# A change to a kernel

A Trainium2 kernel in raw Bass. Each change is traced through the code before it is run; then its result is given, and at the end why.

## The inputs

From the reference program:

~~~python
D_MODEL = 1024
BATCH = 1
SEQ = 512
DEPTH = 2
GRID_W = 64
Q_BLOCK = 128
N_BRANCHES = 4
BRANCH_WIDTH = 256
A_Q_HEADS = 4
A_KV_HEADS = 2
A_HEAD_DIM = 64
ROPE_THETA = 10000.0
SSM_HEADS = 4
SSM_HEAD_DIM = 64
SSM_GROUPS = 2
SSM_STATE = 128
SSM_CONV = 5
SSM_CHUNK = 128
DIFF_HEADS = 4
DIFF_QK_DIM = 32
DIFF_V_DIM = 64
REL_BUCKETS = 32
REL_MAX_DIST = 128
SGU_GROUPS = 4
SGU_GROUP_DIM = 64
SGU_CHUNK = 128
N_EXPERTS = 16
EC_CAPACITY = 2
D_FF_EXPERT = 1024
PLE_DIM = 256
EPS = 1e-6
IN_SIZES = (
    A_Q_HEADS * A_HEAD_DIM, A_KV_HEADS * A_HEAD_DIM, A_KV_HEADS * A_HEAD_DIM,
    SSM_HEADS * SSM_HEAD_DIM, SSM_HEADS * SSM_HEAD_DIM,
    SSM_GROUPS * SSM_STATE, SSM_GROUPS * SSM_STATE, SSM_HEADS, SSM_HEADS,
    DIFF_HEADS * 2 * DIFF_QK_DIM, DIFF_HEADS * 2 * DIFF_QK_DIM, DIFF_HEADS * DIFF_V_DIM,
    2 * SGU_GROUPS * SGU_GROUP_DIM,
)
IN_WIDTH = sum(IN_SIZES)
CONV_CH = SSM_HEADS * SSM_HEAD_DIM + 2 * SSM_GROUPS * SSM_STATE
N_MIXERS = 2
def setup_inputs(seed=0):
    out = dict(first_inputs(seed))
    for name, value in second_inputs(seed + 1).items():
        if name != "x":
            out[name + "_2"] = value
    return out
def setup_inputs(seed=0):
    import zlib
    import numpy as np
    out = dict(_drawn_inputs(seed))
    spreads = {}
    factors = {'g_qnorm': 6.839, 'g_knorm': 6.635, 'd_skip': 2.954, 'g_ple': 3.607, 'ffn_conv_b_2': 2.77}
    for name, (base, spread) in spreads.items():
        noise = np.random.default_rng([zlib.crc32(name.encode()), seed]).standard_normal(out[name].shape)
        drawn = base * np.exp(spread * noise) if base else spread * noise
        out[name] = __import__('jax').numpy.asarray(drawn.astype(out[name].dtype))
    for name, factor in factors.items():
        out[name] = (out[name] * factor).astype(out[name].dtype)
    return out
~~~

## The kernel

This version passes the check below. Parts that the changes do not touch are left out, as marked.

~~~python
import math
from contextlib import ExitStack
import concourse.bass as bass
import numpy as np
from concourse import mybir
F32 = mybir.dt.float32
F32R = mybir.dt.float32r
ALU = mybir.AluOpType
ACT = mybir.ActivationFunctionType
AXX = mybir.AxisListType.X
P = 128
S = 512
D = 1024
TB = S // P
KT = D // P
EPS = 1e-6
DEPTH = 2
NEG = -1.0e30
CQ, CKV, CZ, CX, CB, CC, CDT = 0, 256, 512, 768, 1024, 1280, 1536
CDQ, CDK, CDV, CU, CV = 1544, 1800, 2056, 2312, 2568
# ... lines 21 to 27 stand in the diff
NCOL = _n
COLS2 = {}
_n = 0
for _name, _w in (("g_att", 8), ("b_f", 1), ("g_hgrn", 8), ("lb0", 8), ("lb1", 8), ("g_onorm", 8), ("g_ffn", 16),
# ... lines 32 to 35 left out
class Signal:
# ... lines 37 to 40 left out
    def inc(self):
        self.made += 1
        return self.sem, 1
    def dma(self):
        self.made += 16
        return self.sem, 16
    def ge(self, n):
        return self.sem, self.base + n
    def own(self):
        return self.sem, self.made
class Order:
    def __init__(self, eng, done):
        self.eng, self.done = eng, done
    def __call__(self, ins):
        ins.then_inc(*self.done.inc())
        self.eng.wait_ge(self.done.sem, self.done.made)
class Signals:
# ... lines 58 to 63 left out
    def stage_end(self):
        for s in self.all.values():
            s.base = s.made
# ... lines 67 to 69 left out
            def _(sp):
                for s in self.all.values():
                    sp.sem_clear(s.sem)
# ... lines 73 to 79 left out
    sig = v.sig
# ... lines 81 to 93 left out
def norm_stage(v, g_cols, xs, ahead=None, sync=None, pool=None, small=None):
    nc, sig = v.nc, v.sig
    scaled, turned, hi_done, lo_done = sig("rows_scaled"), sig("norm_turned"), sig("norm_hi"), sig("norm_lo")
    with nc.Block() as block:
        @block.sync
        def _(sp):
            if sync:
                sync(sp)
            if ahead:
                ahead.first_loads(sp)
# ... lines 104 to 133 left out
        def _(pe):
            for kt in range(KT):
                for tb in range(TB):
                    if kt == 0:
                        pe.wait_ge(*scaled.ge(tb + 1))
                    last = pe.transpose(v.ps[kt][:, tb * P:(tb + 1) * P], xs(tb)[:, kt * P:(kt + 1) * P], v.ident[:])
                last.then_inc(*turned.inc())
    sig.stage_end()
class Tile:
    def __init__(self, srcs, groups, needs=None, pre_act=None, pre_dve=None):
        self.srcs, self.groups, self.needs, self.pre_act, self.pre_dve = srcs, groups, needs, pre_act, pre_dve
        self.elems = max(at + int(np.prod(s.shape[1:])) for at, s in srcs)
# ... lines 146 to 152 left out
        nc, sig = v.nc, v.sig
# ... lines 154 to 171 left out
    def ge(self, s, n):
        return s.sem, self.start[s] + n
    def load(self, sp, n):
        for at, src in self.tiles[n].srcs:
# ... lines 176 to 199 left out
        nc, sig = v.nc, v.sig
# ... lines 201 to 212 left out
            def _(sp):
                for n in range(self.loads_before, len(tiles)):
                    if n >= RAW:
                        sp.wait_ge(*self.ge(self.lo_made, n - RAW + 1))
                    self.load(sp, n)
# ... lines 218 to 277 left out
def w_rows(w, c0, n, k0=0, kt=KT):
    return w[k0:k0 + kt * P, c0:c0 + n].rearrange("(k p) c -> p k c", p=P)
def features_out(v, col, cols, act=None, dve=None):
    return Group([((kt * cols + col, P), h_slices(v, kt)) for kt in range(KT)], S, act, dve)
def tokens_out(v, tb, cols, n, act=None, dve=None):
# ... lines 283 to 297 left out
    def __init__(self, scores, keys, value, row, qb, bias=None, close=None, bank=0, closes=False):
        self.scores, self.keys, self.value, self.row, self.qb, self.bias, self.bank, self.closes = scores, keys, value, row, qb, bias, bank, closes
def attention_stage(v, units, n_soft, take_out, scale2=None, head_rows=None, before=None):
    nc, sig = v.nc, v.sig
    N = len(units)
# ... lines 303 to 305 left out
        def sb(name, shape):
            return ctx.enter_context(nc.sbuf_tensor(v.name(name), shape, F32))
# ... lines 308 to 317 left out
        scored, maxed, exped, normed, turned, copied, pv_done, out_taken = (
            sig("scores_ready"), sig("max_ready"), sig("exp_ready"), sig("probs_ready"), sig("probs_turned"),
            sig("turned_copied"), sig("pv_done"), sig("heads_taken"))
        row_sum, row_sb = sig("head_row_sum"), sig("head_row_ready")
        per_head = TB
        block = ctx.enter_context(nc.Block())
# ... lines 324 to 431 left out
def feature_norm_stage(v, jobs, ahead=None):
    nc, sig = v.nc, v.sig
    ctx = ExitStack()
    with ctx:
        def sb(name):
            return ctx.enter_context(nc.sbuf_tensor(v.name(name), [P, S], F32))
        nb = max(len(j[0]) for j in jobs)
        N, RS = len(jobs), 8
# ... lines 440 to 443 left out
        block = ctx.enter_context(nc.Block())
# ... lines 445 to 483 left out
        def _(pe):
            for n, (ins, outs, gains, extra, ones, width) in enumerate(jobs):
                pe.wait_ge(*squared.ge(counts[n + 1]))
                for i in range(len(ins)):
                    last = pe.matmul(v.ps[n % 8][:], ones, sq[n % 2][i][:], start=(i == 0), stop=(i == len(ins) - 1))
                last.then_inc(*summed.inc())
        @block.vector
        def _(dve):
# ... lines 492 to 499 left out
            for n, (ins, outs, gains, extra, ones, width) in enumerate(jobs):
                dve.wait_ge(*rstd.ge(n + 1))
                for i, (a, o) in enumerate(zip(ins, outs)):
                    dst = buffer(n, i) if isinstance(o, tuple) else o
                    if extra is None:
                        dve.scalar_tensor_tensor(out=dst, in0=a, scalar=gains[i], in1=rs[n % RS][:], op0=ALU.mult, op1=ALU.mult).then_inc(*out_f.inc())
                    else:
                        order(dve.scalar_tensor_tensor(out=dst, in0=a, scalar=gains[i], in1=rs[n % RS][:], op0=ALU.mult, op1=ALU.mult))
                        dve.tensor_tensor(dst, dst, extra[i], ALU.mult).then_inc(*out_f.inc())
# ... lines 509 to 514 left out
def split_stage(v, jobs, ahead=None):
    nc, sig = v.nc, v.sig
    hi_done, lo_done = sig("split_hi"), sig("split_lo")
    with nc.Block() as block:
# ... lines 519 to 521 left out
        def _(act):
            for src, hi, lo in jobs:
                act.activation(hi, src, ACT.Copy).then_inc(*hi_done.inc())
            if ahead:
                ahead.first_high(act)
        @block.vector
        def _(dve):
            for n, (src, hi, lo) in enumerate(jobs):
                dve.wait_ge(*hi_done.ge(n + 1))
                dve.tensor_tensor(lo, src, hi.bitcast(F32), ALU.subtract).then_inc(*lo_done.inc())
            if ahead:
                ahead.first_rest(dve)
    sig.stage_end()
class SmallValues:
    def __init__(self, v):
        self.v = v
        self.cols_loaded, self.prods, self.exps = v.sig("cols_loaded"), v.sig("lambda_sums"), v.sig("lambda_exps")
    def load(self, sp):
        sp.dma_start(self.v.cols[:], self.v.io["cols"][self.v.layer, :, :].rearrange("a p c -> p (a c)")).then_inc(*self.cols_loaded.dma())
    def act(self, act):
        v, c, prods, exps = self.v, self.v.col, self.prods, self.exps
# ... lines 543 to 549 stand in the diff
        dve.wait_ge(*self.cols_loaded.ge(16))
        lv = c("lam_vec")
        for i in range(2):
            order(dve.tensor_tensor(v.lam_tmp[:], lv[:, i * 64:i * 64 + 32], lv[:, i * 64 + 32:i * 64 + 64], ALU.mult))
            dve.tensor_reduce(v.small[:, i:i + 1], v.lam_tmp[:], AXX, ALU.add).then_inc(*prods.inc())
            dve.wait_ge(*prods.ge(i + 1))
        dve.tensor_scalar(v.gq[:], c("g_q"), 64.0 ** -0.5, None, ALU.mult)
        dve.tensor_scalar(v.gdiff[:], c("g_diff"), c("lam_init")[:, 1:2], None, ALU.mult)
    def dve_lambda(self, dve):
        v, c = self.v, self.v.col
        order = Order(dve, v.sig("dve_order"))
        dve.wait_ge(*self.exps.ge(3))
        order(dve.tensor_tensor(v.small[:, 4:5], v.small[:, 3:4], v.small[:, 2:3], ALU.subtract))
        order(dve.tensor_tensor(v.neg_lam[:], v.small[:, 4:5], c("lam_init")[:, 0:1], ALU.subtract))
def ssm_stage(v, conv, dt_rows, z, y_hi_lo):
    nc, sig = v.nc, v.sig
    xh, bt, ct = conv[0:2], conv[2:4], conv[4:6]
    c = v.col
    ctx = ExitStack()
# ... lines 569 to 708 stand in the diff
    with ctx:
        def sb(name, shape, dt=F32):
            return ctx.enter_context(nc.sbuf_tensor(v.name(name), shape, dt))
# ... lines 712 to 720 left out
        loaded, turned, copied, mixed, biased, hi_done = (sig("sgu_loaded"), sig("sgu_turned"), sig("sgu_copied"), sig("sgu_mixed"), sig("sgu_biased"), sig("sgu_hi"))
        tables, swapped, roped = sig("rope_tables_loaded"), sig("rope_swapped"), sig("rope_done")
        with nc.Block() as block:
            @block.sync
            def _(sp):
                sp.dma_start(cos[:], v.io["c_cos"]).then_inc(*tables.dma())
                sp.dma_start(sin[:], v.io["c_sin"]).then_inc(*tables.dma())
                sp.dma_start(ws[:], v.io["w_spatial_t"][layer, :, :, :].rearrange("a p g t -> p (a g) t")).then_inc(*loaded.dma())
                sp.dma_start(bs[:], v.io["b_spatial_r"][layer, :, :, :].rearrange("a p g t -> p (a g) t")).then_inc(*loaded.dma())
            @block.tensor
            def _(pe):
                for i in range(2):
                    for b in range(TB):
                        last = pe.transpose(v.ps[i][:, b * P:(b + 1) * P], vn[i][:, b * P:(b + 1) * P], v.ident[:])
                    last.then_inc(*turned.inc())
# ... lines 736 to 758 left out
            def _(pool):
                for h in range(4):
                    r = (1 - h % 2) * 64
                    pool.memset(k_pad[h][r:r + 64, :], 0.0)
# ... lines 763 to 781 left out
def relative_bias_stage(v):
    nc, sig = v.nc, v.sig
    W = 1024
    scratch = nc.dram_tensor("rel_scratch", [4, P * W], F32, kind="Internal").ap()
    ctx = ExitStack()
    with ctx:
# ... lines 788 to 791 left out
        with nc.Block() as block:
            @block.sync
            def _(sp):
# ... lines 795 to 802 left out
                for h in range(4):
                    src = scratch[h:h + 1, 127:127 + P * (W - 1)].rearrange("a (p w) -> p (a w)", w=W - 1)[:, 0:896]
# ... lines 805 to 808 left out
            def _(pe):
                pe.wait_ge(*tables.ge(32))
                for h in range(4):
                    for c in range(2):
                        pe.matmul(v.ps[2 * h + c][:], table[:, h, :], onehot[:, c * S:(c + 1) * S], start=True, stop=True).then_inc(*made.inc())
            @block.scalar
            def _(act):
                for i in range(8):
                    act.wait_ge(*made.ge(i + 1))
                    act.activation(wide[:, i // 2, (i % 2) * S:(i % 2 + 1) * S], v.ps[i][:], ACT.Copy).then_inc(*copied.inc())
            @block.vector
            def _(dve):
                dve.memset(v.eps[:], EPS)
                dve.memset(v.ones_row[:], 1.0)
    sig.stage_end()
def mixer(v):
    nc, sig, layer = v.nc, v.sig, v.layer
    w_in = v.io["w_in"][layer, :, :].rearrange("a k n -> (a k) n")
    c = v.col
    outer = ExitStack()
    with outer:
# ... lines 830 to 834 left out
        with ExitStack():
            def sb(scope, name, shape, dt=F32):
                return scopes[scope].enter_context(nc.sbuf_tensor(v.name(name), shape, dt))
            z = sb("b", "z", [P, 2, S])
            xbc = sb("b", "xbc", [P, 6, S + 4])
            dt_rows = sb("b", "dt_rows", [8, S])
# ... lines 841 to 865 left out
            tiles = [
                Tile([(0, w_rows(w_in, CQ, 256))], [features_out(v, b * P, 256, copy_to(q[:, b, :])) for b in range(2)]),
                Tile([(0, w_rows(w_in, CKV, 256))], [features_out(v, 0, 256, copy_to(k[:]))] + [
                    Group([(h_slices(v, kt, tb * P, P), (kt * 256 + P, P)) for kt in range(KT)], P, copy_to(val[:, tb, :])) for tb in range(TB)]),
                Tile([(0, w_rows(w_in, CZ, 256))], [features_out(v, b * P, 256, silu_to(z[:, b, :])) for b in range(2)]),
            ] + [
# ... lines 872 to 878 stand in the diff
                Tile([(0, w_rows(w_in, CU, 256))], [features_out(v, b * P, 256, gelu_to(uv[:, b, :])) for b in range(2)]),
                Tile([(0, w_rows(w_in, CV, 256))], [features_out(v, b * P, 256, gelu_to(uv[:, 2 + b, :])) for b in range(2)]),
            ]
            with ExitStack() as p_ctx:
# ... lines 883 to 885 left out
                def convolve(i):
                    def pre(dve):
                        dve.wait_ge(*took.ge(2 * i + 2))
                        for b in range(2):
# ... lines 890 to 893 left out
                            for j in range(1, 5):
                                ins = dve.scalar_tensor_tensor(out=acc, in0=xbc[:, k, j:j + S], scalar=cw[:, 5 * k + j:5 * k + j + 1], in1=acc, op0=ALU.mult, op1=ALU.add)
                                if j < 4:
                                    v.order(ins)
                            ins.then_inc(*conv_done.inc())
# ... lines 899 to 913 left out
            k_pad = [scopes["d"].enter_context(nc.sbuf_tensor(v.name(f"k_pad{h}"), [P, S], F32)) for h in range(4)]
            sgu_rope_stage(v, [uv[:, i, :] for i in range(4)], layer, branch(3), q, k[:], k_pad)
            with ExitStack() as c_ctx:
                o = c_ctx.enter_context(nc.sbuf_tensor(v.name("o_c"), [P, 2, S], F32))
                units = [Unit([[(dq[:, h // 2, qb * P:(qb + 1) * P], dk_pad[:, h // 2, (h % 2) * 2 + j, :], 0, S)] for j in range(2)], S,
                              lambda kb, h=h: dval[:, kb, h * 64:(h + 1) * 64], (h % 2) * 64, qb,
                              bias=v.rel[:, h, 384 - qb * P:384 - qb * P + S], closes=(h % 2 == 1 and qb == TB - 1))
# ... lines 921 to 923 left out
            with ExitStack() as a_ctx:
                o = a_ctx.enter_context(nc.sbuf_tensor(v.name("o_a"), [P, 2, S], F32))
                units = [Unit([[(q[:, h // 2, qb * P:(qb + 1) * P], k_pad[h][:], 0, S)]], S,
# ... lines 927 to 935 left out
        with ExitStack() as m_ctx:
            m_hi = m_ctx.enter_context(nc.sbuf_tensor(v.name("merged_hi"), [P, KT, S], F32R))
            m_lo = m_ctx.enter_context(nc.sbuf_tensor(v.name("merged_lo"), [P, KT, S], F32R))
            with ExitStack() as g_ctx:
                gate = [g_ctx.enter_context(nc.sbuf_tensor(v.name(f"gate{i}"), [P, S], F32)) for i in range(5)]
                acc = [g_ctx.enter_context(nc.sbuf_tensor(v.name(f"macc{i}"), [P, S], F32)) for i in range(2)]
# ... lines 942 to 966 left out
def moe(v):
    nc, sig, layer = v.nc, v.sig, v.layer
    NE, CAP = 16, 64
    NP = NE // 2
# ... lines 971 to 973 left out
        def sb(name, shape, dt=F32):
            return ctx.enter_context(nc.sbuf_tensor(v.name(name), shape, dt))
# ... lines 976 to 992 left out
        def tmp(name, shape, dt=F32):
# ... lines 994 to 1001 left out
        loaded, split_hi, split_lo, logits, nmax, exped, normed, turned, t_copied, slots, slots_turned = (
            sig("router_loaded"), sig("router_hi"), sig("router_lo"), sig("router_logits"), sig("router_max"), sig("router_exp"),
            sig("affinity_ready"), sig("affinity_turned"), sig("affinity_t_copied"), sig("slots_ready"), sig("slots_turned"))
# ... lines 1005 to 1206 left out
            def _(dve):
                vector_pick(dve, 0)
                vector_weight(dve, 0)
                vector_pair(dve, 0, False)
                with dve.Fori(1, NP - 1) as i:
                    vector_pair(dve, i, False)
                vector_pair(dve, NP - 1, True)
            @block.scalar
            def _(act):
                scalar_pick_rows(act, 0)
                scalar_pick_scatter(act, 0)
                scalar_pair(act, 0, False)
                with act.Fori(1, NP - 1) as i:
                    scalar_pair(act, i, False)
                scalar_pair(act, NP - 1, True)
# ... lines 1222 to 1233 left out
    nc, sig, layer = v.nc, v.sig, v.layer
# ... lines 1235 to 1270 left out
    nc, sig = v.nc, v.sig
# ... lines 1272 to 1277 left out
        def sb(name, dt=F32):
            return ctx.enter_context(nc.sbuf_tensor(v.name(name), [P, S], dt))
# ... lines 1280 to 1283 left out
        silued, y_done, hi_done, lo_done = sig("ffn_silu"), sig("ffn_product"), sig("ffn_hi"), sig("ffn_lo")
# ... lines 1285 to 1330 left out
        order = []
# ... lines 1332 to 1338 left out
        for kind, s in order:
# ... lines 1340 to 1348 left out
        for n, (kind, s) in enumerate(order):
# ... lines 1350 to 1355 left out
    nc, sig = v.nc, v.sig
# ... lines 1357 to 1362 left out
            def sb(name, shape, dt=F32):
                return ctx.enter_context(nc.sbuf_tensor(v.name(name), shape, dt))
# ... lines 1365 to 1405 left out
                def _(act):
                    act.wait_ge(*d_sig.ge(1))
                    act.activation(t[1][:], t[1][:], ACT.Exp, scale=-1.0).then_inc(*a_sig.inc())
                    act.wait_ge(*a_sig.ge(1))
                    act.activation(t[2][:], t[1][:], ACT.Ln, bias=v.ones_row[0:H, 0:1]).then_inc(*a_sig.inc())
# ... lines 1411 to 1423 left out
    nc, sig = v.nc, v.sig
# ... lines 1425 to 1432 left out
            def sb(name, shape, dt=F32):
                return ctx.enter_context(nc.sbuf_tensor(v.name(name), shape, dt))
# ... lines 1435 to 1439 left out
                def _(act):
                    act.wait_ge(*lbs.ge(1))
                    act.activation(lb[:, 0, :], lb[:, 0, :], ACT.Exp).then_inc(*exps.inc())
                    act.activation(lb[:, 1, :], lb[:, 1, :], ACT.Exp).then_inc(*exps.inc())
# ... lines 1444 to 1634 left out
def gained_norm_stage(v, gains, dst, store=False, loads=()):
    nc, sig = v.nc, v.sig
    with ExitStack() as ctx:
# ... lines 1638 to 1640 left out
        with nc.Block() as block:
            @block.sync
            def _(sp):
# ... lines 1644 to 1648 left out
                if store:
                    for tb in range(TB):
                        sp.wait_ge(*ready.ge(tb + 1))
                        sp.dma_start(v.out[tb * P:(tb + 1) * P, :], dst[:, tb, :]).then_inc(*stored.dma())
                    sp.wait_ge(*stored.ge(16 * TB))
            @block.scalar
            def _(act):
                mean_square_roots(v, lambda tb: xs[:, tb, :], act=act)
            @block.vector
            def _(dve):
                mean_square_roots(v, lambda tb: xs[:, tb, :], dve=dve)
                dve.wait_ge(*loaded.ge(16))
                for tb in range(TB):
                    dve.scalar_tensor_tensor(out=dst[:, tb, :], in0=v.x[:, tb, :], scalar=v.rstd[:, tb:tb + 1], in1=g[:],
                                             op0=ALU.mult, op1=ALU.mult).then_inc(*ready.inc())
    sig.stage_end()
def program(nc, io, out, parts="mefhg"):
    v = Env()
    v.nc, v.io, v.out = nc, io, out
# ... lines 1668 to 1673 left out
    with ctx:
        v.sig = Signals(nc, ctx)
        def sb(n, shape, dt=F32):
            return ctx.enter_context(nc.sbuf_tensor(n, shape, dt))
        v.ps = [ctx.enter_context(nc.psum_tensor(f"bank{i}", [P, S], F32)) for i in range(8)]
        v.x = sb("x", [P, TB, D])
        v.h_hi, v.h_lo = sb("h_hi", [P, KT, S], F32R), sb("h_lo", [P, KT, S], F32R)
        v.ident, v.blk64, v.ones, v.rot, v.mask = (sb(n, [P, P]) for n in ("identity", "ones_by_64", "ones", "rope_swap", "causal_mask"))
        v.tri = sb("triangles", [P, 2, P])
        v.iota64, v.ones_row, v.eps = sb("iota64", [P, 64]), sb("ones_row", [P, S]), sb("eps", [P, 1])
# ... lines 1684 to 1687 left out
        first = ExitStack()
        with first:
            def sb1(n, shape):
# ... lines 1691 to 1697 stand in the diff
            with nc.Fori(0, DEPTH) as layer:
                v.layer, v.layer_at = bass.ds(layer, 1), layer
                v.small_values = SmallValues(v)
# ... lines 1701 to 1703 left out
                        def _(sp):
                            v.small_values.load(sp)
                            sp.wait_ge(*v.small_values.cols_loaded.ge(16))
# ... lines 1707 to 1714 left out
        v.cols = sb("cols_second", [P, NCOL2])
# ... lines 1716 to 1727 left out
def shape_constants():
    i = np.arange(P)
    t = np.arange(S)
    f32 = np.float32
# ... lines 1732 to 1737 stand in the diff
    rot = np.zeros((P, P))
    for base in range(0, P, 32):
        for j in range(16):
# ... lines 1741 to 1754 left out
def laid_out(inp):
    f32 = np.float32
    L = DEPTH
    io = {}
    for n in ("w_in", "w_branch", "w_branch_gate", "w_out", "w_router", "w_exp_gate", "w_exp_up", "w_exp_down", "w_ple_gate", "w_ple",
              "att_w_in_2", "att_w_out_2", "hgrn_w_in_2", "hgrn_w_out_2", "ffn_w_up_2", "ffn_w_down_2"):
        io[n] = inp[n]
# ... lines 1762 to 1771 left out
    cols = np.zeros((L, P, NCOL), f32)
    def put(n, a):
        at, wd = COLS[n]
        cols[:, :a.shape[1], at:at + wd] = a
# ... lines 1776 to 1778 left out
    put("g_q", np.tile(inp["g_qnorm"], (1, 2))[:, :, None])
    put("g_k", np.tile(inp["g_knorm"], (1, 2))[:, :, None])
    put("conv_w", np.transpose(inp["conv_w"].reshape(L, 5, 6, P), (0, 3, 2, 1)).reshape(L, P, 30))
    put("conv_b", by_block(inp["conv_b"]))
    put("d_skip", by_block(np.repeat(inp["d_skip"], 64, axis=1)))
    put("g_ssm", by_block(inp["g_ssm"]))
# ... lines 1785 to 1791 stand in the diff
    put("lam_init", np.repeat(np.stack([init, 1.0 - init], 1)[:, None, :].astype(f32), P, axis=1))
    io["cols"] = cols
    cols2 = np.zeros((P, NCOL2), f32)
    def put2(n, a):
        at, wd = COLS2[n]
# ... lines 1797 to 1808 left out
def kernel(**inputs):
# ... lines 1810 to 1813 left out
    io = {n: nc.dram_tensor(f"in_{n}", a.shape, mybir.dt.from_np(a.dtype), kind="ExternalInput").ap() for n, a in data.items()}
# ... lines 1815 to 1818 left out
~~~

## The check

Each version is built for the chip and then run in the instruction-level simulator with its race detector on. The run must end, and the outputs must be finite and agree with the reference within bounds. A version can fail by a data race, a semaphore race, a deadlock, NaN or inf, wrong values, a read of memory that it has not written, or a refusal by the build. The simulator fills memory that was never written with NaN and refuses most reads of bytes that still belong to an earlier tile.

## Change 1, to the kernel above

~~~diff
--- before.py
+++ after.py
@@ -21,7 +21,7 @@
 COLS = {}
 _n = 0
 for _name, _w in (("g_mix", 8), ("g_moe", 8), ("g_ple", 8), ("g_q", 1), ("g_k", 1), ("conv_w", 30), ("conv_b", 6),
-                  ("d_skip", 2), ("g_ssm", 2), ("g_diff", 1), ("g_sgu", 2), ("dt_bias", 1), ("a_log", 1),
+                  ("d_skip", 2), ("g_ssm", 2), ("g_diff", 1), ("g_sgu", 2), ("dt_bias", 1), ("a_log", 8),
                   ("lam_vec", 128), ("lam_init", 2)):
     COLS[_name] = (_n, _w)
     _n += _w
@@ -543,7 +543,7 @@
         act.wait_ge(*prods.ge(2))
         act.activation(v.small[:, 2:3], v.small[:, 0:1], ACT.Exp).then_inc(*exps.inc())
         act.activation(v.small[:, 3:4], v.small[:, 1:2], ACT.Exp).then_inc(*exps.inc())
-        act.activation(v.expa[0:8, :], c("a_log")[0:8, :], ACT.Exp).then_inc(*exps.inc())
+        act.activation(v.expa[:], c("a_log"), ACT.Exp).then_inc(*exps.inc())
     def dve_sums(self, dve):
         v, c, prods = self.v, self.v.col, self.prods
         order = Order(dve, v.sig("dve_order"))
@@ -569,140 +569,233 @@
     with ctx:
         def sb(name, shape, dt=F32):
             return ctx.enter_context(nc.sbuf_tensor(v.name(name), shape, dt))
-        dt = sb("dt", [P, S])
-        dta = sb("dta", [P, S])
-        tmp = [sb(f"dt_tmp{i}", [8, S]) for i in range(3)]
-        sums = [[sb(f"sums{d}{b}", [P, S]) for b in range(TB)] for d in range(2)]
-        cols = sb("sum_cols", [P, 3, TB, 8])
-        x_tok = sb("x_tok", [P, TB, 256])
-        gt = [[sb(f"gt{g}{b}", [P, S]) for b in range(TB)] for g in range(2)]
-        prepared = sig("ssm_rows_zeroed")
+        u, e1, l1, r1, dt, dta = (sb(n, [P, TB, 8]) for n in ("dt_raw", "dt_exp", "dt_log", "dt_rest", "dt", "dta"))
+        decays = sb("ssm_decays", [P, 64])
+        to_end = [decays[:, 16 * d:16 * d + 16].rearrange("p (b h) -> p b h", b=TB) for d in range(2)]
+        chunk_decay = decays[:, 32:64]
+        x_tok, b_tok = sb("x_tok", [P, TB, 256]), sb("b_tok", [P, TB, 256])
+        x_dt, x_end = [[sb(f"{n}{d}", [P, TB, 256]) for d in range(2)] for n in ("x_dt", "x_end")]
+        gm = [[sb(f"g_masked{g}{d}", [P, S]) for d in range(2)] for g in range(2)]
+        NL, NE, NW = 3, 3, 3
+        steps_in = [sb(f"decay_steps{i}", [P, TB, P]) for i in range(NL)]
+        decay = [sb(f"decay{i}", [P, S]) for i in range(NE)]
+        wgt = [sb(f"weights{i}", [P, S]) for i in range(NW)]
+        from_start = [sb(f"from_start{j}", [P, S]) for j in range(4)]
+        prev = [sb(f"prev_state{j}", [P, 3, P]) for j in range(4)]
+        off = [sb(f"y_off{j}", [P, S]) for j in range(4)]
+        y = [sb(f"y{g}", [P, S]) for g in range(2)]
+        strict = sb("strict_triangles", [P, 2, P])
+        dt_turned, dt_sig, act_sig, dta_ok = sig("dt_turned"), sig("ssm_dve"), sig("ssm_act"), sig("dta_ready")
+        x_turned, b_turned, x_copied, b_copied = sig("ssm_x_turned"), sig("ssm_b_turned"), sig("ssm_x_copied"), sig("ssm_b_copied")
+        g_done, g_masked, sums_done, decays_ok, x_dt_ok, x_end_ok = (
+            sig("ssm_g"), sig("ssm_g_masked"), sig("decay_sums"), sig("decays_ready"), sig("x_dt_ready"), sig("x_end_ready"))
+        steps_ok, rows_done, rows_exp, w_ok, y_done = sig("decay_steps_ready"), sig("decay_rows"), sig("decay_exp"), sig("weights_ready"), sig("y_summed")
+        s_done, s_ok, off_done, off_ok = sig("states_summed"), sig("states_ready"), sig("y_off_summed"), sig("y_off_ready")
+        items = [(j, kind) for j in range(4) for kind in (0, 1, 2)]
+        N = len(items)
+        items_of_unit = [t for t in range(N) if items[t][1] < 2]
+        def units_before(t):
+            return sum(kind < 2 for _, kind in items[:t])
+        def chunks(d):
+            return (0, 1, 2) if d == 0 else (3, 2, 1)
+        def rows_bank(t):
+            return v.ps[1 + t % 2]
+        strict_loaded = sig("strict_loaded")
         with nc.Block() as block:
-            dt_sig, act_sig, turned, taken, g_done = sig("ssm_dve"), sig("ssm_act"), sig("ssm_turned"), sig("ssm_taken"), sig("ssm_g")
+            @block.sync
+            def _(sp):
+                sp.dma_start(strict[:], v.io["c_strict"]).then_inc(*strict_loaded.dma())
             @block.gpsimd
             def _(pool):
-                for a in [dt] + sums[0] + sums[1]:
-                    pool.memset(a[:], 0.0).then_inc(*prepared.inc())
+                pool.wait_ge(*strict_loaded.ge(16))
+                pool.wait_ge(*dta_ok.ge(1))
+                for t, (j, kind) in enumerate(items):
+                    if kind < 2:
+                        n, d, h = units_before(t), j % 2, 2 * (j // 2) + kind
+                        if n >= NL:
+                            pool.wait_ge(*rows_done.ge(items_of_unit[n - NL] + 1))
+                        pool.tensor_tensor(steps_in[n % NL][:], strict[:, d:d + 1, :].to_broadcast([P, TB, P]),
+                                           dta[:, :, 4 * d + h:4 * d + h + 1].to_broadcast([P, TB, P]), ALU.mult).then_inc(*steps_ok.inc())
             @block.vector
             def _(dve):
                 order = Order(dve, sig("dve_order"))
-                t0, t1, t2 = tmp[0][:], tmp[1][:], tmp[2][:]
-                order(dve.tensor_scalar(t0, dt_rows, c("dt_bias")[0:8, :], None, ALU.add))
-                dve.scalar_tensor_tensor(out=t1, in0=t0, scalar=-1.0, in1=t0, op0=ALU.mult, op1=ALU.max).then_inc(*dt_sig.inc())
+                dve.wait_ge(*dt_turned.ge(1))
+                order(dve.tensor_copy(u[:], v.ps[0][:, 0:32].rearrange("p (b c) -> p b c", b=TB)))
+                dve.scalar_tensor_tensor(out=r1[:], in0=u[:], scalar=-1.0, in1=u[:], op0=ALU.mult, op1=ALU.max).then_inc(*dt_sig.inc())
                 dve.wait_ge(*act_sig.ge(1))
-                dve.tensor_scalar(t2, t1, 1.0, None, ALU.add).then_inc(*dt_sig.inc())
+                dve.tensor_scalar(r1[:], e1[:], 1.0, None, ALU.add).then_inc(*dt_sig.inc())
                 dve.wait_ge(*act_sig.ge(2))
-                order(dve.tensor_scalar(t2, t2, 1.0, 1e-30, ALU.subtract, ALU.max))
-                order(dve.reciprocal(t2, t2))
-                order(dve.tensor_tensor(t2, t2, t1, ALU.mult))
-                order(dve.tensor_tensor(t2, t2, dta[0:8, :], ALU.mult))
-                order(dve.tensor_scalar(t0, t0, 0.0, None, ALU.max))
-                dve.wait_ge(*prepared.ge(9))
-                order(dve.tensor_tensor(dt[0:8, :], t0, t2, ALU.add))
-                order(dve.tensor_scalar(dta[0:8, :], dt[0:8, :], v.expa[0:8, :], -1.0, ALU.mult, ALU.mult))
-                for b in range(TB):
-                    lo, hi = b * P, (b + 1) * P
-                    dve.tensor_tensor_scan(sums[0][b][0:8, lo:S], dta[0:8, lo:S], v.ones_row[0:8, lo:S], 0.0, ALU.add, ALU.mult).then_inc(*dt_sig.inc())
-                    rev = slice(hi - 1, None, -1)
-                    dve.tensor_tensor_scan(sums[1][b][0:8, rev], dta[0:8, rev], v.ones_row[0:8, 0:hi], 0.0, ALU.add, ALU.mult).then_inc(*dt_sig.inc())
-                dve.wait_ge(*turned.ge(1))
-                dve.tensor_scalar(cols[:, 0:2, :, :], v.ps[0][:, 0:64].rearrange("p (a b c) -> p a b c", a=2, b=TB), -1.0, None, ALU.mult)
-                dve.tensor_copy(cols[:, 2, :, :], v.ps[0][:, 64:96].rearrange("p (b c) -> p b c", b=TB))
+                order(dve.tensor_scalar(r1[:], r1[:], 1.0, 1e-30, ALU.subtract, ALU.max))
+                order(dve.reciprocal(r1[:], r1[:]))
+                order(dve.tensor_tensor(r1[:], r1[:], e1[:], ALU.mult))
+                order(dve.tensor_tensor(r1[:], r1[:], l1[:], ALU.mult))
+                order(dve.tensor_scalar(u[:], u[:], 0.0, None, ALU.max))
+                order(dve.tensor_tensor(dt[:], u[:], r1[:], ALU.add))
+                dve.scalar_tensor_tensor(out=dta[:], in0=dt[:], scalar=-1.0, in1=v.expa[:].unsqueeze(1).to_broadcast([P, TB, 8]),
+                                         op0=ALU.mult, op1=ALU.mult).then_inc(*dta_ok.inc())
+                dve.wait_ge(*x_copied.ge(2))
+                for d in range(2):
+                    dve.tensor_tensor(x_dt[d][:].rearrange("p b (h q) -> p b h q", h=4), x_tok[:].rearrange("p b (h q) -> p b h q", h=4),
+                                      dt[:, :, 4 * d:4 * d + 4].unsqueeze(3).to_broadcast([P, TB, 4, 64]), ALU.mult).then_inc(*x_dt_ok.inc())
+                for g in range(2):
+                    for d in range(2):
+                        dve.wait_ge(*g_done.ge(g + 1))
+                        dve.tensor_tensor(gm[g][d][:].rearrange("p (b l) -> p b l", b=TB), v.ps[3 + g][:].rearrange("p (b l) -> p b l", b=TB),
+                                          v.tri[:, d:d + 1, :].to_broadcast([P, TB, P]), ALU.mult).then_inc(*g_masked.inc())
+                dve.wait_ge(*decays_ok.ge(1))
+                dve.wait_ge(*x_dt_ok.ge(2))
+                for d in range(2):
+                    dve.tensor_tensor(x_end[d][:].rearrange("p b (h q) -> p b h q", h=4), x_dt[d][:].rearrange("p b (h q) -> p b h q", h=4),
+                                      to_end[d].unsqueeze(3).to_broadcast([P, TB, 4, 64]), ALU.mult).then_inc(*x_end_ok.inc())
+                dve.wait_ge(*g_masked.ge(4))
+                def weigh(t):
+                    j, kind = items[t]
+                    n = units_before(t)
+                    dve.wait_ge(*rows_exp.ge(t + 1))
+                    if n >= NW:
+                        dve.wait_ge(*y_done.ge(n - NW + 1))
+                    dve.tensor_tensor(wgt[n % NW][:], decay[n % NE][:], gm[j // 2][j % 2][:], ALU.mult).then_inc(*w_ok.inc())
+                def carry(j):
+                    g, d = divmod(j, 2)
+                    dve.wait_ge(*s_done.ge(j + 1))
+                    src = v.ps[5 + j % 2]
+                    order(dve.tensor_copy(prev[j][:, 0, :], src[:, 0:P]))
+                    for m in (1, 2):
+                        for hh in range(2):
+                            at = chunks(d)[m] * 8 + 4 * d + 2 * g + hh
+                            q = slice(hh * 64, hh * 64 + 64)
+                            ins = dve.scalar_tensor_tensor(out=prev[j][:, m, q], in0=prev[j][:, m - 1, q], scalar=chunk_decay[:, at:at + 1],
+                                                           in1=src[:, m * P + hh * 64:m * P + hh * 64 + 64], op0=ALU.mult, op1=ALU.add)
+                            if m == 1 or hh == 0:
+                                order(ins)
+                    ins.then_inc(*s_ok.inc())
+                def take_off(j):
+                    d = j % 2
+                    lo, hi = (P, S) if d == 0 else (0, S - P)
+                    dve.wait_ge(*off_done.ge(j + 1))
+                    dve.wait_ge(*rows_exp.ge(3 * j + 3))
+                    dve.tensor_tensor(off[j][:, lo:hi], v.ps[7 - 7 * (j % 2)][:, lo:hi], from_start[j][:, lo:hi], ALU.mult).then_inc(*off_ok.inc())
+                def finish(g):
+                    dve.wait_ge(*y_done.ge(4 * g + 4))
+                    order(dve.scalar_tensor_tensor(out=y[g][:], in0=xh[g], scalar=c("d_skip")[:, g:g + 1], in1=v.ps[3 + g][:], op0=ALU.mult, op1=ALU.add))
+                    dve.wait_ge(*off_ok.ge(2 * g + 2))
+                    order(dve.tensor_tensor(y[g][:, P:S], y[g][:, P:S], off[2 * g][:, P:S], ALU.add))
+                    order(dve.tensor_tensor(y[g][:, 0:S - P], y[g][:, 0:S - P], off[2 * g + 1][:, 0:S - P], ALU.add))
+                    order(dve.tensor_tensor(y[g][:], y[g][:], z[g], ALU.mult))
+                for j in range(4):
+                    weigh(3 * j)
+                    weigh(3 * j + 1)
+                    carry(j)
+                    if j >= 1:
+                        take_off(j - 1)
+                    if j == 3:
+                        finish(0)
+                take_off(3)
+                finish(1)
             @block.scalar
             def _(act):
+                for i in range(2):
+                    act.wait_ge(*x_turned.ge(i + 1))
+                    act.activation(x_tok[:, :, i * P:(i + 1) * P], v.ps[1 + i][:].rearrange("p (b c) -> p b c", b=TB), ACT.Copy).then_inc(*x_copied.inc())
                 act.wait_ge(*dt_sig.ge(1))
-                act.activation(tmp[1][:], tmp[1][:], ACT.Exp, scale=-1.0).then_inc(*act_sig.inc())
+                act.activation(e1[:], r1[:], ACT.Exp, scale=-1.0).then_inc(*act_sig.inc())
                 act.wait_ge(*dt_sig.ge(2))
-                act.activation(dta[0:8, :], tmp[2][:], ACT.Ln).then_inc(*act_sig.inc())
-                for i in range(2):
-                    act.wait_ge(*g_done.ge(i + 1))
-                    act.activation(x_tok[:, :, i * P:(i + 1) * P], v.ps[1 + i][:].rearrange("p (b c) -> p b c", b=TB), ACT.Copy)
+                act.activation(l1[:], r1[:], ACT.Ln).then_inc(*act_sig.inc())
                 for g in range(2):
-                    for b in range(TB):
-                        k = g * TB + b
-                        act.wait_ge(*g_done.ge(3 + k))
-                        act.activation(gt[g][b][:], v.ps[3 + k % 4][:], ACT.Copy).then_inc(*taken.inc())
+                    act.wait_ge(*b_turned.ge(g + 1))
+                    act.activation(b_tok[:, :, g * P:(g + 1) * P], v.ps[5 + g][:].rearrange("p (b c) -> p b c", b=TB), ACT.Copy).then_inc(*b_copied.inc())
+                act.wait_ge(*sums_done.ge(1))
+                act.activation(decays[:], v.ps[0][:, 32:96], ACT.Exp).then_inc(*decays_ok.inc())
+                for t, (j, kind) in enumerate(items):
+                    act.wait_ge(*rows_done.ge(t + 1))
+                    n = units_before(t)
+                    if kind < 2 and n >= NE:
+                        act.wait_ge(*w_ok.ge(n - NE + 1))
+                    dst = decay[n % NE] if kind < 2 else from_start[j]
+                    act.activation(dst[:], rows_bank(t)[:], ACT.Exp).then_inc(*rows_exp.inc())
             @block.tensor
             def _(pe):
+                for b in range(TB):
+                    last = pe.transpose(v.ps[0][:, b * 8:b * 8 + 8], dt_rows[:, b * P:(b + 1) * P], v.ident[0:8, 0:8])
+                last.then_inc(*dt_turned.inc())
                 for i in range(2):
                     for b in range(TB):
                         last = pe.transpose(v.ps[1 + i][:, b * P:(b + 1) * P], xh[i][:, b * P:(b + 1) * P], v.ident[:])
+                    last.then_inc(*x_turned.inc())
+                for g in range(2):
+                    for b in range(TB):
+                        last = pe.matmul(v.ps[3 + g][:, b * P:(b + 1) * P], bt[g][:, b * P:(b + 1) * P], ct[g][:, b * P:(b + 1) * P], start=True, stop=True)
                     last.then_inc(*g_done.inc())
                 for g in range(2):
                     for b in range(TB):
-                        k = g * TB + b
-                        if k >= 4:
-                            pe.wait_ge(*taken.ge(k - 3))
-                        pe.matmul(v.ps[3 + k % 4][:], bt[g][:, b * P:(b + 1) * P], ct[g], start=True, stop=True).then_inc(*g_done.inc())
-                pe.wait_ge(*dt_sig.ge(2 + 2 * TB))
-                for b in range(TB):
-                    for a, src in enumerate((sums[0][b], sums[1][b], dt)):
-                        last = pe.matmul(v.ps[0][:, (a * TB + b) * 8:(a * TB + b) * 8 + 8], src[:, b * P:(b + 1) * P], v.ident[:, 0:8], start=True, stop=True)
-                last.then_inc(*turned.inc())
+                        last = pe.transpose(v.ps[5 + g][:, b * P:(b + 1) * P], bt[g][:, b * P:(b + 1) * P], v.ident[:])
+                    last.then_inc(*b_turned.inc())
+                pe.wait_ge(*dta_ok.ge(1))
+                pe.wait_ge(*strict_loaded.ge(16))
+                for d in range(2):
+                    pe.matmul(v.ps[0][:, 32 + 16 * d:48 + 16 * d], strict[:, d, :], dta[:, :, 4 * d:4 * d + 4], start=True, stop=True)
+                pe.matmul(v.ps[0][:, 64:96], v.ones[:], dta[:], start=True, stop=True).then_inc(*sums_done.inc())
+                def rows(t):
+                    j, kind = items[t]
+                    g, d = divmod(j, 2)
+                    if t < 2:
+                        pe.wait_ge(*x_copied.ge(2))
+                    else:
+                        pe.wait_ge(*rows_exp.ge(t - 1))
+                    n = units_before(t)
+                    if kind < 2:
+                        pe.wait_ge(*steps_ok.ge(n + 1))
+                    for b in range(TB):
+                        at = 4 * d + 2 * g
+                        st = steps_in[n % NL][:, b, :] if kind < 2 else dta[:, b, at:at + 2].unsqueeze(2).to_broadcast([P, 2, 64])
+                        last = pe.matmul(rows_bank(t)[:, b * P:(b + 1) * P], st, v.tri[:, d, :], start=True, stop=True)
+                    last.then_inc(*rows_done.inc())
+                def products(t):
+                    j, kind = items[t]
+                    g, d = divmod(j, 2)
+                    n, h = units_before(t), 2 * g + kind
+                    pe.wait_ge(*w_ok.ge(n + 1))
+                    if n == 0:
+                        pe.wait_ge(*g_masked.ge(4))
+                        pe.wait_ge(*x_dt_ok.ge(2))
+                    for b in range(TB):
+                        last = pe.matmul(v.ps[3 + g][kind * 64:kind * 64 + 64, b * P:(b + 1) * P], x_dt[d][:, b, h * 64:(h + 1) * 64],
+                                         wgt[n % NW][:, b * P:(b + 1) * P], start=(d == 0), stop=(d == 1))
+                    last.then_inc(*y_done.inc())
+                def states(j):
+                    g, d = divmod(j, 2)
+                    if j == 0:
+                        pe.wait_ge(*b_copied.ge(2))
+                    if d == j:
+                        pe.wait_ge(*x_end_ok.ge(d + 1))
+                    if j >= 2:
+                        pe.wait_ge(*s_ok.ge(j - 1))
+                    for m, b in enumerate(chunks(d)):
+                        last = pe.matmul(v.ps[5 + j % 2][:, m * P:(m + 1) * P], b_tok[:, b, g * P:(g + 1) * P], x_end[d][:, b, g * P:(g + 1) * P], start=True, stop=True)
+                    last.then_inc(*s_done.inc())
+                def from_states(j):
+                    g, d = divmod(j, 2)
+                    pe.wait_ge(*s_ok.ge(j + 1))
+                    if j == 1:
+                        pe.wait_ge(*decays_ok.ge(1))
+                    if j >= 2:
+                        pe.wait_ge(*off_ok.ge(j - 1))
+                    for m, b in enumerate(chunks(d)):
+                        to = b + 1 - 2 * d
+                        last = pe.matmul(v.ps[7 - 7 * (j % 2)][:, to * P:(to + 1) * P], prev[j][:, m, :], ct[g][:, to * P:(to + 1) * P], start=True, stop=True)
+                    last.then_inc(*off_done.inc())
+                for t in range(N + 3):
+                    if t < N:
+                        rows(t)
+                    if t < N and items[t][1] == 1:
+                        states(items[t][0])
+                    if t >= 2 and t - 2 < N and items[t - 2][1] < 2:
+                        products(t - 2)
+                    if t >= 4 and t % 3 == 1:
+                        from_states(t // 3 - 1)
+                from_states(3)
         sig.stage_end()
-        NA, NW = 4, 3
-        arg = [sb(f"decay{i}", [P, S]) for i in range(NA)]
-        wgt = [sb(f"weights{i}", [P, S]) for i in range(NW)]
-        r_ps = [v.ps[0], v.ps[1], v.ps[4]]
-        units = [(h, b, d) for h in range(4) for b in range(TB) for d in range(2)]
-        rows_done, arg_done, exp_done, masked, w_done, y_done = (
-            sig("decay_rows"), sig("decay_args"), sig("decay_exp"), sig("decay_masked"), sig("weights_ready"), sig("y_summed"))
-        with nc.Block() as block:
-            def span(b, d):
-                return (b * P, S) if d == 0 else (0, (b + 1) * P)
-            @block.tensor
-            def _(pe):
-                for i in range(len(units) + 3):
-                    if i < len(units):
-                        h, b, d = units[i]
-                        lo, hi = span(b, d)
-                        if i >= len(r_ps):
-                            pe.wait_ge(*arg_done.ge(i - len(r_ps) + 1))
-                        pe.matmul(r_ps[i % 3][:, lo:hi], v.ident[:, d * 4 + h:d * 4 + h + 1].to_broadcast([P, P]), sums[d][b][:, lo:hi], start=True, stop=True).then_inc(*rows_done.inc())
-                    if i >= 3:
-                        h, b, d = units[i - 3]
-                        lo, hi = span(b, d)
-                        pe.wait_ge(*w_done.ge(i - 2))
-                        pe.matmul(v.ps[2 + h // 2][(h % 2) * 64:(h % 2) * 64 + 64, lo:hi], x_tok[:, b, h * 64:(h + 1) * 64], wgt[(i - 3) % NW][:, lo:hi],
-                                  start=(b == 0 and d == 0), stop=(b == TB - 1 and d == 1)).then_inc(*y_done.inc())
-            @block.vector
-            def _(dve):
-                order = Order(dve, sig("dve_order"))
-                for i in range(len(units) + 2):
-                    if i < len(units):
-                        h, b, d = units[i]
-                        lo, hi = span(b, d)
-                        dve.wait_ge(*rows_done.ge(i + 1))
-                        if i >= NA:
-                            dve.wait_ge(*w_done.ge(i - NA + 1))
-                        dve.tensor_scalar(arg[i % NA][:, lo:hi], r_ps[i % 3][:, lo:hi], cols[:, d, b, d * 4 + h:d * 4 + h + 1], 0.0, ALU.add, ALU.min).then_inc(*arg_done.inc())
-                    if i >= 2:
-                        t = i - 2
-                        h, b, d = units[t]
-                        lo, hi = span(b, d)
-                        dve.wait_ge(*exp_done.ge(t + 1))
-                        a = arg[t % NA]
-                        order(dve.tensor_tensor(a[:, b * P:(b + 1) * P], a[:, b * P:(b + 1) * P], v.tri[:, d, :], ALU.mult))
-                        if t >= NW:
-                            dve.wait_ge(*y_done.ge(t - NW + 1))
-                        dve.scalar_tensor_tensor(out=wgt[t % NW][:, lo:hi], in0=a[:, lo:hi], scalar=cols[:, 2, b, d * 4 + h:d * 4 + h + 1],
-                                                 in1=gt[h // 2][b][:, lo:hi], op0=ALU.mult, op1=ALU.mult).then_inc(*w_done.inc())
-            @block.scalar
-            def _(act):
-                for i, (h, b, d) in enumerate(units):
-                    lo, hi = span(b, d)
-                    act.wait_ge(*arg_done.ge(i + 1))
-                    act.activation(arg[i % NA][:, lo:hi], arg[i % NA][:, lo:hi], ACT.Exp).then_inc(*exp_done.inc())
-        sig.stage_end()
-        with nc.Block() as block:
-            @block.vector
-            def _(dve):
-                order = Order(dve, sig("dve_order"))
-                for i in range(2):
-                    order(dve.scalar_tensor_tensor(out=wgt[i][:], in0=xh[i], scalar=c("d_skip")[:, i:i + 1], in1=v.ps[2 + i][:], op0=ALU.mult, op1=ALU.add))
-                    order(dve.tensor_tensor(wgt[i][:], wgt[i][:], z[i], ALU.mult))
-        sig.stage_end()
-        feature_norm_stage(v, [([wgt[0][:], wgt[1][:]], y_hi_lo, [c("g_ssm")[:, i:i + 1] for i in range(2)], None, v.ones[:], 256)])
+        feature_norm_stage(v, [([y[0][:], y[1][:]], y_hi_lo, [c("g_ssm")[:, i:i + 1] for i in range(2)], None, v.ones[:], 256)])
 def sgu_rope_stage(v, u_v, layer, o_hi_lo, q, k, k_pad):
     nc, sig = v.nc, v.sig
     ctx = ExitStack()
@@ -872,7 +965,7 @@
                 Tile([(0, w_rows(w_in, c0, 256))], [features_out(v, b * P, 256, None, dcopy_to(xbc[:, 2 * i + b, 2:S + 2])) for b in range(2)])
                 for i, c0 in enumerate((CX, CB, CC))
             ] + [
-                Tile([(0, w_rows(w_in, CDT, P))], [features_out(v, 0, P, lambda act, ps: act.activation(dt_rows[:], ps[0:8, :], ACT.Copy))]),
+                Tile([(0, w_rows(w_in, CDT, P))], [features_out(v, 0, P, lambda act, ps: act.activation(dt_rows[:], ps[0:8, :], ACT.Identity, bias=c("dt_bias")[0:8, :]))]),
                 Tile([(0, w_rows(w_in, CDQ, 256))], [features_out(v, b * P, 256, scaled_query(b)) for b in range(2)]),
                 Tile([(0, w_rows(w_in, CDK, 256))], [features_out(v, b * P, 256, padded_keys(b)) for b in range(2)]),
                 Tile([(0, w_rows(w_in, CDV, 256))], [tokens_out(v, tb, 256, 256, copy_to(dval[:, tb, :])) for tb in range(TB)]),
@@ -1691,7 +1784,7 @@
                 return first.enter_context(nc.sbuf_tensor(n, shape, F32))
             v.rel, v.cols = sb1("rel_bias", [P, 4, 896]), sb1("cols", [P, NCOL])
             v.lam_tmp, v.small, v.neg_lam, v.gq, v.gdiff, v.expa = (sb1("lam_tmp", [P, 32]), sb1("small", [P, 8]), sb1("neg_lam", [P, 1]),
-                                                                   sb1("gq", [P, 1]), sb1("gdiff", [P, 1]), sb1("exp_a", [P, 1]))
+                                                                   sb1("gq", [P, 1]), sb1("gdiff", [P, 1]), sb1("exp_a", [P, 8]))
             relative_bias_stage(v)
             v.col = lambda n: v.cols[:, COLS[n][0]:COLS[n][0] + COLS[n][1]]
             v.sig.clear()
@@ -1732,6 +1825,7 @@
     out = {"c_ident": np.eye(P), "c_blk64": (i[:, None] // 64 == i[None, :] // 64), "c_ones": np.ones((P, P)),
            "c_mask": np.where(i[None, :] > i[:, None], NEG, 0.0),
            "c_tri": np.stack([i[None, :] >= i[:, None], i[None, :] <= i[:, None]], 1),
+           "c_strict": np.stack([i[None, :] < i[:, None], i[None, :] > i[:, None]], 1),
            "c_chunk_tri": (i[None, :] >= i[:, None]) & (i[:, None] // 64 == i[None, :] // 64),
            "c_chunk_mask": np.broadcast_to(t % 64 != 0, (P, S)),
            "c_iota64": np.broadcast_to(np.arange(64), (P, 64))}
@@ -1785,7 +1879,7 @@
     put("g_diff", np.tile(inp["g_diff"], (1, 2))[:, :, None])
     put("g_sgu", by_block(inp["g_sgu"]))
     put("dt_bias", np.concatenate([inp["dt_bias_f"], inp["dt_bias_b"]], 1)[:, :, None])
-    put("a_log", np.concatenate([inp["a_log_f"], inp["a_log_b"]], 1)[:, :, None])
+    put("a_log", np.repeat(np.concatenate([inp["a_log_f"], inp["a_log_b"]], 1)[:, None, :], P, axis=1))
     lam = np.concatenate([inp[f"lambda_{n}"] for n in ("q1", "k1", "q2", "k2")], 1)
     put("lam_vec", np.repeat(lam[:, None, :], P, axis=1))
     init = np.array([0.8 - 0.6 * math.exp(-0.3 * i) for i in range(L)])
~~~

### Trace

1. Hunks, in order.
   - COLS: `a_log` grows from 1 to 8 columns.
   - SmallValues: `v.expa[:]` is now [P, 8], from `c("a_log")`.
   - `ssm_stage` is rewritten: new SBUF buffers; banks 0 (dt, sums, odd y_off), 1-2 (x, rows), 3-4 (G, then y), 5-6 (b, states), 7 (even y_off); about 20 semaphores; gpsimd multiplies; `feature_norm_stage` reads `y`.
   - CDT tile: Identity with bias `dt_bias`.
   - `exp_a` becomes [P, 8].
   - `c_strict` is added to the constants.
   - `put("a_log")` repeats over P.

2. Are `a_log` and `expa` filled on all rows? `np.repeat(...[:, None, :], P, axis=1)` gives [L, 128, 8], and `put` writes width 8. `v.expa` is [P, 8], so the Exp has matching shapes. `dt_bias` keeps width 1, so `[0:8, :]` is a [8, 1] bias. `cols` is loaded, and waited for with `cols_loaded.ge(16)`, in an earlier block. These hunks hold. `c_strict` is [P, 2, P] and loads into `strict` of the same shape; pool and PE both wait for `strict_loaded.ge(16)`.

3. Front part. PE transposes dt into bank 0 columns 0:32; DVE copies them after `dt_turned`. DVE writes r1, ACT writes e1, DVE rewrites r1 after `act_sig.ge(1)`, ACT takes Ln, and DVE waits `act_sig.ge(2)`. PE's sums into bank 0 columns 32:96 come after `dta_ok`, which follows the DVE copy. ACT reads them after `sums_done`. Closed by those waits. The gpsimd operands `strict`, `dta` and `steps_in` are all SBUF, as the Trainium skill's PSUM page demands of that engine.

4. Ring buffers. `steps_in[n % 3]`: unit n=3 is item t=4, and pool waits for `rows_done` of item `items_of_unit[0]`=0, so 1. `rows(t)` waits `rows_exp.ge(t - 1)`: t=2 needs 1, the exp of t=0 on the same bank 1; t=11 needs 10, the exp of t=9. `decay` waits `w_ok.ge(n-2)`, `wgt` waits `y_done.ge(n-2)`. All are consistent for three slots. Banks 1-2 start after `x_copied.ge(2)`.

5. Can the queues lock? PE: t=1 `states(0)` needs `b_copied` 2 and `x_end_ok` 1, which DVE makes before `weigh`. t=2 `products(0)` needs `w_ok` 1. t=4 `from_states(0)` needs `s_ok` 1, from `carry(0)`, which needs only `s_done` 1. t=7: `states(2)` needs `s_ok` 1, `from_states(1)` needs `s_ok` 2, from `carry(1)` after `weigh(3)` and `weigh(4)`, whose rows were issued by t=4. t=10: `from_states(2)` needs `off_ok` 1, given by `take_off(0)` after `carry(1)`. No cycle appears.

6. Accumulation in `products`: `start=(d == 0), stop=(d == 1)` inside a loop over four b, all in bank 3+g. For j=0, kind 0 on partitions 0-63, b=0 starts and sets bits on columns 0:128; b=1 starts too. Does that second start disturb columns 0:128? By the Trainium skill's PSUM page, a first matmul clears the written-bits of the whole 2 KiB bank on the quadrants it writes. After b=3 only columns 384:512 have bits set. At j=1 (d=1, no start), columns 0:384 have clear bits and are overwritten instead of added to. The forward part of y is lost for three of four blocks. The old code avoided this with one start over the full 0:S. On a chip this is a wrong-value fault.

7. The end of the PE loop: `for t in range(N + 3)` with N = 12 runs t = 0..14. `if t >= 4 and t % 3 == 1: from_states(t // 3 - 1)` fires at t=4 (0), 7 (1), 10 (2) and 13 (13 // 3 - 1 = 3). After the loop stands `from_states(3)` again. Does the state for j=3 therefore run twice? Yes: `off_done` reaches 5 and not 4.

8. What does the second run touch? j=3 has d=1, bank `7 - 7 * 1` = 0, columns `to` = b-1 for b = 3, 2, 1, so 256:384, 128:256, 0:128. Its waits are `s_ok.ge(4)` and `off_ok.ge(2)`, both already met by the first run. On the other side `take_off(3)` waits `off_done.ge(4)` and `rows_exp.ge(12)`, then reads `v.ps[0][:, 0:384]`. Count 4 is the first run's last matmul. Nothing makes PE's second set of three matmuls wait for `off_ok.ge(4)`, and nothing makes DVE wait for `off_done` 5.

9. Could something else order them? The t=14 trip has no rows (t ≥ N) and its `products(12 - 0)` guard needs `items[12]`, which fails at `t - 2 < N`; t=13 products is `items[11]`, kind 2, so skipped. PE goes straight from the first `from_states(3)` to the second. DVE may read bank 0 while PE writes the same columns: same bank, same quadrants, two engines, which the Trainium skill's PSUM page calls a collision. The values written are equal, but the accesses are unordered on every schedule.

10. Remaining places. `carry` reads bank 5+j%2 after `s_done`; `states(j)` for j ≥ 2 waits `s_ok.ge(j-1)`. `take_off` even j uses bank 7, and `from_states(2)` waits `off_ok.ge(1)`. `finish(0)` waits `y_done.ge(4)` while PE writes bank 4 for g=1. These hold. SBUF grows by roughly 17 KiB in this stage; the total cannot be formed from the printed lines.

11. Weighing. Two faults stand: the bank-wide clear in `products` (wrong values on a chip) and the duplicated `from_states(3)` against `take_off(3)` in bank 0, unordered on every schedule and a matter for the race detector. A data race on PSUM bank 0 is the expected first failure, with wrong values behind it.

Verdict before the run: it fails with a data race (chance of passing: 3 in 100).

### Result

The version was refused by the build.

~~~text
AssertionError: matmul: the stationary operand (lhsT) lowers to [[32, 128], [1, 2], [0, 64]], which must be a [K, M] pattern with exactly one free dimension (got 3 dims including the partition dim); slice or rearrange lhsT so its free dims merge (the compiler back end: "RHS AP can only have one free dimension")
  line 1027, in mixer: ssm_stage(v, [xbc[:, i, 2:S + 2] for i in range(6)], dt_rows[:], [z[:, i, :] for i in range(2)], branch(1))
  line 716, in ssm_stage: @block.tensor
  line 789, in _: rows(t)
  line 751, in rows: last = pe.matmul(rows_bank(t)[:, b * P:(b + 1) * P], st, v.tri[:, d, :], start=True, stop=True)
~~~

## Trying a fix

The build refuses a stationary operand that lowers to [[32, 128], [1, 2], [0, 64]]. `dta` has rows of TB * 8 = 32 elements; `at:at + 2` gives [1, 2] and `unsqueeze(2).to_broadcast([P, 2, 64])` adds [0, 64]: two free dims. Items 0 and 1 use contiguous `steps_in`, so `rows(2)`, the first kind 2, trips on that changed line. A repair must repeat each head's column 64 times with one free dim. Two matmuls, one per head, into partition halves do this without another buffer or semaphore. Other printed stationaries have one free dim. Two faults behind it are mended too: step 6's repeated starts, by one start and one stop per accumulation group, and step 7's second `from_states(3)`, by deletion.

~~~diff
--- before.py
+++ after.py
@@ -748,6 +748,10 @@
                     for b in range(TB):
                         at = 4 * d + 2 * g
-                        st = steps_in[n % NL][:, b, :] if kind < 2 else dta[:, b, at:at + 2].unsqueeze(2).to_broadcast([P, 2, 64])
-                        last = pe.matmul(rows_bank(t)[:, b * P:(b + 1) * P], st, v.tri[:, d, :], start=True, stop=True)
+                        if kind < 2:
+                            last = pe.matmul(rows_bank(t)[:, b * P:(b + 1) * P], steps_in[n % NL][:, b, :], v.tri[:, d, :], start=True, stop=True)
+                        else:
+                            for hh in range(2):
+                                last = pe.matmul(rows_bank(t)[hh * 64:hh * 64 + 64, b * P:(b + 1) * P], dta[:, b, at + hh:at + hh + 1].to_broadcast([P, 64]),
+                                                 v.tri[:, d, :], start=True, stop=True)
                     last.then_inc(*rows_done.inc())
                 def products(t):
@@ -761,5 +765,5 @@
                     for b in range(TB):
                         last = pe.matmul(v.ps[3 + g][kind * 64:kind * 64 + 64, b * P:(b + 1) * P], x_dt[d][:, b, h * 64:(h + 1) * 64],
-                                         wgt[n % NW][:, b * P:(b + 1) * P], start=(d == 0), stop=(d == 1))
+                                         wgt[n % NW][:, b * P:(b + 1) * P], start=(d == 0 and b == 0), stop=(d == 1 and b == TB - 1))
                     last.then_inc(*y_done.inc())
                 def states(j):
@@ -794,5 +798,4 @@
                     if t >= 4 and t % 3 == 1:
                         from_states(t // 3 - 1)
-                from_states(3)
         sig.stage_end()
         feature_norm_stage(v, [([y[0][:], y[1][:]], y_hi_lo, [c("g_ssm")[:, i:i + 1] for i in range(2)], None, v.ones[:], 256)])
~~~

Each stationary becomes [[32, 128], [0, 64]], like the old broadcast of an identity column; the halves at partitions 0 and 64 match the head layout of `prev`. One start clears the bank's bits for its quadrants, later blocks overwrite, and the backward pass adds. `off_done` ends at 4, so `take_off(3)` stands alone. Risks: space for `feature_norm_stage` with about 18 KiB more held, and how the simulator takes groups interleaved in different quadrants. Passing is likelier than not. Chance of passing: 75 in 100.

The patched version passed the check.

The pass confirms that the split operand builds and that the version with all three hunks runs clean and agrees with the reference; it was not run on a chip. It cures the refusal and keeps the rewritten stage; of the lines that the change added, it takes out only the second call of `from_states(3)` and replaces the refused operand and the start and stop flags. Each kind 2 item now issues eight matmuls in place of four. The start and stop flags and the deleted `from_states(3)` were never tested alone, so neither is proven by this pass.

## Why change 1 failed

The build's rule decides: outside the DoubleRow modes, a stationary operand is `[K, M]` with one free dimension. Dimensions merge only when the outer step equals the inner step times the inner count; an inner step of 0 under an outer step of 1 fails that for any count above one. The removed code was protected because it broadcast a single identity column, which leaves one free dimension.

On a chip. The build refuses this version, so no program exists and nothing reaches a chip.

The trace in hindsight. The miss is in step 4: it took `rows(t)` only for bank order and slot counts and did not test its operand, `dta[:, b, at:at + 2].unsqueeze(2).to_broadcast([P, 2, 64])`. Step 3 checked the new Pool operands for memory only, and no step counted the free dimensions of a PE operand.

Steps 6 to 9 found two further faults, in the start flags and in the second `from_states(3)`. The patched version removes both, but no run shows what either would have done. Step 11 ranked a race first that the build never let happen.

To carry over. When a rewrite feeds a matmul a new stationary operand, above all one built with `unsqueeze` and `to_broadcast`, write out its step and count per dimension and see that the free ones merge into one, before tracing semaphores.
